# A change to a kernel

A Trainium2 kernel in raw Bass. Each change is traced through the code before it is run; then its result is given, and at the end why.

## The inputs

From the reference program:

~~~python
D_MODEL = 1024
BATCH = 1
SEQ = 512
DEPTH = 1
HEAD_DIM = 64
N_HEADS_NSA = 8
N_KV_NSA = 2
G_NSA = N_HEADS_NSA // N_KV_NSA
N_HEADS_SWA = 8
N_KV_SWA = 2
G_SWA = N_HEADS_SWA // N_KV_SWA
D_NSA = N_HEADS_NSA * HEAD_DIM
D_SWA = N_HEADS_SWA * HEAD_DIM
D_MIX = D_NSA + D_SWA
N_HEADS_TOTAL = N_HEADS_NSA + N_HEADS_SWA
KV_NSA = N_KV_NSA * HEAD_DIM
KV_SWA = N_KV_SWA * HEAD_DIM
N_NSA_BRANCHES = 3
IN_SPLITS = (D_NSA,) + (KV_NSA,) * (2 * N_NSA_BRANCHES) + (N_HEADS_NSA * N_NSA_BRANCHES, D_SWA, KV_SWA, KV_SWA)
N_IN = sum(IN_SPLITS)
CMP_LEN = 32
CMP_STRIDE = 16
CMP_HIDDEN = 256
SEL_LEN = 64
SEL_TOPK = 16
SEL_CHUNK = 64
NSA_WINDOW = 512
SWA_WINDOW = 128
BLOCK_Q = 128
N_EXPERTS = 16
N_GROUPS = 4
EXPERTS_PER_GROUP = N_EXPERTS // N_GROUPS
TOP_K = 2
D_EXPERT = 512
EPS = 1e-6
NEG_INF = -1e30
ATTN_SCALE = HEAD_DIM ** -0.5
kernel_name = 'hybrid_nsa_swa_sink_grouped_moe_adaln'
~~~

The reference program's inputs, by name, type and shape:

~~~text
x: float32 [1, 512, 1024]
c: float32 [1, 1024]
w_router: float32 [1024, 16]
ada_w: float32 [1, 1024, 6144]
ada_b: float32 [1, 6144]
norm1_g: float32 [1, 1024]
norm2_g: float32 [1, 1024]
w_in: float32 [1, 1024, 2072]
w_out: float32 [1, 1024, 1024]
nsa_q_gain: float32 [1, 64]
nsa_k_gain: float32 [1, 3, 64]
cmp_pos_k: float32 [1, 32, 64]
cmp_pos_v: float32 [1, 32, 64]
cmp_w1_k: float32 [1, 2048, 256]
cmp_w2_k: float32 [1, 256, 64]
cmp_w1_v: float32 [1, 2048, 256]
cmp_w2_v: float32 [1, 256, 64]
swa_q_gain: float32 [1, 64]
swa_k_gain: float32 [1, 64]
swa_sinks: float32 [1, 8]
beta_nsa: float32 [1, 512]
beta_swa: float32 [1, 512]
moe_w1: float32 [1, 16, 1024, 512]
moe_w3: float32 [1, 16, 1024, 512]
moe_w2: float32 [1, 16, 512, 1024]
~~~

## The kernel

This version passes the check below. Parts that the changes do not touch are left out, as marked.

~~~python
from contextlib import ExitStack
import concourse.bass as bass
from concourse import mybir
ALU = mybir.AluOpType
ACT = mybir.ActivationFunctionType
AX = mybir.AxisListType
F32 = mybir.dt.float32
BF16 = mybir.dt.bfloat16
I32 = mybir.dt.int32
U32 = mybir.dt.uint32
P = 128
T, D = 512, 1024
TT = T // P
KD = D // P
DH = 64
HN, HS, KV = 8, 8, 2
GQ = HN // KV
AUG = DH + 2
CMP_LEN, CMP_STRIDE, CMP_HID = 32, 16, 256
NC = (T - CMP_LEN) // CMP_STRIDE + 1
SWA_WINDOW = 128
NE, NG, EPG, DE = 16, 4, 4, 512
EPS = 1e-6
NEG = -1e30
C_QN, C_KC, C_VC, C_KSL, C_VSL, C_KW, C_VW, C_GATE, C_QS, C_KS, C_VS = (
# ... lines 26 to 29 left out
MAXB = (2 * T) // P + NE - 1
def decoder_layer(nc, x, c, w_router, ada_w, ada_b, norm1_g, norm2_g, w_in, w_out, nsa_q_gain, nsa_k_gain,
                  cmp_pos_k, cmp_pos_v, cmp_w1_k, cmp_w2_k, cmp_w1_v, cmp_w2_v, swa_q_gain, swa_k_gain,
                  swa_sinks, beta_nsa, beta_swa, moe_w1, moe_w3, moe_w2, out, taps=None):
# ... lines 34 to 36 left out
    with ctx:
        def sb(name, shape, dt=F32):
            return ctx.enter_context(nc.sbuf_tensor(name, shape, dt))
        def sem(name):
            return ctx.enter_context(nc.semaphore(name))
        x_sb = sb("x_sb", [P, TT, D])
        norm_x = sb("norm_x", [P, TT, D])
        featT = sb("featT", [P, KD, T])
        ring = sb("ring", [P, 2, 12288])
# ... lines 46 to 48 left out
        gate2_row = sb("gate2_row", [P, D])
# ... lines 50 to 59 left out
        ident = sb("ident", [P, P])
# ... lines 61 to 65 left out
        mod_col = sb("mod_col", [P, 4 * KD])
# ... lines 67 to 69 left out
        junk = stage[:, 0, 0:D]
        hstat = sb("hstat", [P, TT, N_R])
        hrstd = sb("hrstd", [P, TT, N_R])
        att = stage[:, :, :].rearrange("p b n -> p (b n)")
        def view(at, *shape):
            n = 1
            for d in shape:
                n *= d
            v = att[:, at[0]:at[0] + n]
            at[0] += n
            if len(shape) == 2:
                v = v.rearrange("p (a b) -> p a b", a=shape[0])
            if len(shape) == 3:
                v = v.rearrange("p (a b c) -> p a b c", a=shape[0], b=shape[1])
            return v
        at = [0]
        qhat = view(at, 2, TT, AUG)
        qT = view(at, 2, T)
        probs = view(at, 4, T)
        probsT = view(at, 2, T)
        zT = probs.rearrange("p a b -> p (a b)")[:, 0:2 * T].rearrange("p (a b) -> p a b", a=2)
        kchat = view(at, KV, AUG)
        assert at[0] <= 6144
# ... lines 93 to 106 left out
        squares = norm_x[:, :, :].rearrange("p i (c n) -> p (i c) n", c=2)
        cmpmask = sb("cmpmask", [P, TT, NC])
        causal = sb("causal", [P, P], BF16)
        before = sb("before", [P, P], BF16)
        allmask = sb("allmask", [P, P], BF16)
        tpos = sb("tpos", [P, TT])
        tpos_i = sb("tpos_i", [P, TT], I32)
        cpos = sb("cpos", [P, 1])
        cpos_i = sb("cpos_i", [P, 1], I32)
# ... lines 116 to 119 left out
        sums = sb("sums", [P, 4, 2])
        fac = sb("fac", [P, 4, 2])
        esink = sb("esink", [P, 4, 2])
        kcss = sb("kcss", [P, 4])
        cmp_w1 = ring[:, 0, 0:CMP_LEN * CMP_HID].rearrange("p (l n) -> p l n", l=CMP_LEN)
# ... lines 125 to 132 stand in the diff
        aff, first, second, gate, cand, aff2 = [view(at, TT, NE) for _ in range(6)]
        top1, top2, gscore, gsel, gcand = [view(at, TT, NG) for _ in range(5)]
        orstd = view(at, 2 * TT)
# ... lines 136 to 142 stand in the diff
        S2 = [ctx.enter_context(nc.psum_tensor(f"score{i}", [P, 2, 512], F32)) for i in range(2)]
        banks = [S2[0][:, 0, :], S2[0][:, 1, :], S2[1][:, 0, :], S2[1][:, 1, :]]
        banks += [ctx.enter_context(nc.psum_tensor(f"bank{i}", [P, 512], F32))[:, :] for i in range(4, 8)]
        s_small = sem("s_small")
        s_x = sem("s_x")
# ... lines 148 to 179 left out
        s_out = sem("s_out")
# ... lines 181 to 255 left out
        r_xh = sem("r_xh")
        r_tr = sem("r_tr")
        r_ev_a = sem("r_ev_a")
        r_ev_v = sem("r_ev_v")
        r_lg = sem("r_lg")
        r_lm = sem("r_lm")
# ... lines 262 to 275 stand in the diff
        ada_t = ada_w[0].rearrange("(k p) n -> k p n", p=P)
        win_t = w_in[0].rearrange("(k p) n -> p k n", p=P)
        def REST(eng, body, last=GQ):
            with eng.Fori(1, last) as i:
                body(i, False)
        KSRC = [(C_KSL, R_KSL, 2), (C_KW, R_KW, 3), (C_KS, R_KS, 5)]
        V_COL = {0: C_VSL, 1: C_VW, 2: C_VS}
        def swap_kv(cols, swapped):
            if swapped:
                return cols.rearrange("p (v s d) -> p s v d", v=KV, s=2)
            return cols.rearrange("p (s v d) -> p s v d", v=KV, s=2)
# ... lines 287 to 292 stand in the diff
            sp.dma_start(vrow[0:8, :], c.rearrange("a (r n) -> (a r) n", n=P)).then_inc(s_small, 16)
            sp.dma_start(vrow[8:16, :], norm1_g.rearrange("a (r n) -> (a r) n", n=P)).then_inc(s_small, 16)
            sp.dma_start(vrow[16:24, :], norm2_g.rearrange("a (r n) -> (a r) n", n=P)).then_inc(s_small, 16)
            for b in range(2):
                half = slice(b * GQ * DH, (b + 1) * GQ * DH)
                sp.dma_start(vrow[24:28, b * DH:(b + 1) * DH], beta_nsa[0, half].rearrange("(i d) -> i d", d=DH)).then_inc(s_small, 16)
                sp.dma_start(vrow[28:32, b * DH:(b + 1) * DH], beta_swa[0, half].rearrange("(i d) -> i d", d=DH)).then_inc(s_small, 16)
            sp.dma_start(pos_row[:, 0:DH], cmp_pos_k[0]).then_inc(s_small, 16)
            sp.dma_start(pos_row[:, DH:P], cmp_pos_v[0]).then_inc(s_small, 16)
            def load_ada(n):
                g, k = n // KD, n % KD
                if n >= 3:
                    sp.wait_ge(s_ada_used, n - 2)
                sp.dma_start(stage[:, n % 3, :], ada_t[k, :, g * 2048:(g + 1) * 2048]).then_inc(s_ada_w[n % 3], 16)
            for n in range(3):
                load_ada(n)
            sp.dma_start(x_sb[:], x_t).then_inc(s_x, 16)
            for n in range(3, KD):
                load_ada(n)
            for g, (c0, w) in enumerate(W_GROUPS[:3]):
                sp.dma_start(w_stage[:, g, :, 0:w], win_t[:, :, c0:c0 + w]).then_inc(s_win[g], 16)
            for n in range(KD, 3 * KD):
                load_ada(n)
            sp.wait_ge(s_pj, 5 * TT)
            for n, (w1, w2) in enumerate(((cmp_w1_k, cmp_w2_k), (cmp_w1_v, cmp_w2_v))):
# ... lines 318 to 323 stand in the diff
                    rows = w_out[0, g * 512 + b * 256:g * 512 + (b + 1) * 256, :]
                    sp.dma_start(w_out_sb[b * DH:(b + 1) * DH, 4 * g:4 * g + 4, :], rows.rearrange("(i d) n -> d i n", d=DH)).then_inc(s_wo, 16)
            def load_expert(e, b):
                for m, w in enumerate((moe_w1, moe_w3, moe_w2)):
                    sp.dma_start(exp_w[b][m], w[0, bass.ds(e, 1)].rearrange("a (k p) n -> p (a k) n", p=P)).then_inc(e_w[b], 16)
            sp.wait_ge(w_pv, 16)
# ... lines 330 to 347 stand in the diff
                step.n += 1
                ins.then_inc(s_act, 1)
                act.wait_ge(s_act, step.n)
            step.n = 0
            gains = [nsa_q_gain[0:1], nsa_k_gain[0, 0:1], nsa_k_gain[0, 1:2], nsa_k_gain[0, 2:3], swa_q_gain[0:1], swa_k_gain[0:1]]
            for n, g in enumerate(gains):
                act.dma_start(gain_row[n:n + 1, 0:DH], g).then_inc(s_small, 16)
            act.dma_start(sinks[:], swa_sinks.broadcast_to([P, HS])).then_inc(s_sinks, 16)
# ... lines 356 to 359 left out
            nc.scalar.activation(cond_e[:], vcol[:, 0:8], ACT.Exp, scale=-1.0).then_inc(s_ce, 1)
            act.wait_ge(s_x, 16)
            for i in range(TT):
                nc.scalar.activation(norm_x[:, i, :], x_sb[:, i, :], ACT.Square, accum_out=ssq[:, i:i + 1]).then_inc(s_ssq, 1)
            act.wait_ge(s_modc, 1)
            for k in range(1, KD, 2):
                act.wait_ge(s_tr, k + 1)
                nc.scalar.activation(featT[:, k, :], banks[k % 4][:], ACT.Identity, scale=mod_col[:, k:k + 1],
                                     bias=mod_col[:, 8 + k:9 + k]).then_inc(s_u_a, 1)
            for g, (c0, n) in enumerate(W_GROUPS):
                for i in range(1, TT, 2):
                    act.wait_ge(s_pj, g * TT + i + 1)
                    lo = 0
                    if g == 1:
                        lo = 2 * P
                        nc.scalar.activation(swap_kv(proj[:, i, C_KC:C_KC + lo], True), swap_kv(banks[4 + i][:, 0:lo], False), ACT.Copy)
                    nc.scalar.activation(proj[:, i, c0 + lo:c0 + n], banks[4 + i][:, lo:n], ACT.Copy).then_inc(s_pje_a, 1)
                act.wait_ge(s_pje_v, 2 * (g + 1))
                act.wait_ge(s_pje_a, 2 * (g + 1))
                at0, c1, w1 = [(0, C_QN, 512), (0, C_KSL, 128), (512, C_KW, 128), (2048, C_QS, 512), (1024, C_KS, 128)][g]
                if g == 1:
                    act.wait_ge(s_hred, 1)
                nc.scalar.activation(sqf[:, at0:at0 + TT * w1].rearrange("p (i n) -> p i n", i=TT), proj[:, :, c1:c1 + w1],
# ... lines 383 to 387 left out
            nc.scalar.activation(gates[:], proj[:, :, C_GATE:C_GATE + 3 * HN], ACT.Exp, scale=-1.0).then_inc(s_gexp, 1)
            for n in range(6):
                act.wait_ge(s_kt, n + 1)
                nc.scalar.activation(kT[0:AUG, n, :], banks[n % 2][0:AUG, :], ACT.Copy,
                                     scale=gain_col[:, KSRC[n // 2][2]:KSRC[n // 2][2] + 1]).then_inc(s_kT, 1)
            for n in range(2):
                act.wait_ge(s_zt, n + 1)
                nc.scalar.activation(zT[:, n, :], banks[2 + n][:], ACT.Copy).then_inc(s_zT, 1)
# ... lines 396 to 404 left out
            nc.scalar.activation(kcT[0:AUG, :, :], banks[6][0:AUG, 0:KV * NC].rearrange("p (a n) -> p a n", a=KV), ACT.Copy,
                                 scale=gain_col[:, 1:2]).then_inc(s_kcT, 1)
            def queries_T(i, b, qt, qT_sem, gain):
                act.wait_ge(qt, 2 * i + b + 1)
                nc.scalar.activation(qT[0:AUG, b, :], banks[7][0:AUG, :], ACT.Copy, scale=gain_col[:, gain:gain + 1]).then_inc(qT_sem, 1)
            def out_T(i, chunk, beta, sem):
                nc.scalar.activation(squares[:, bass.ds(i + chunk, 1), :].rearrange("p a n -> p (a n)"), banks[6][:], ACT.Square)
                nc.scalar.activation(featT[:, bass.ds(i + chunk, 1), :].rearrange("p a n -> p (a n)"), banks[6][:], ACT.Copy,
                                     scale=vcol[:, bass.ds(i + beta, 1)]).then_inc(sem, 1)
            def pT_out(g, q, fresh):
# ... lines 415 to 418 left out
                nc.scalar.activation(probsT[:, 1, 0:w], banks[5][:, 0:w], ACT.Copy).then_inc(n_pT_a, 1)
            def nsa(i, first):
                queries_T(i, 0, n_qt, n_qT, 0)
                queries_T(i, 1, n_qt, n_qT, 0)
                for u in range(8):
# ... lines 424 to 433 left out
                    for r in range(2):
                        ins = nc.scalar.activation(probs[:, 2 * b + r, 0:w], S2[b][:, r, 0:w], ACT.Exp,
                                                   bias=nmax[:, b, r:r + 1], accum_out=sums[:, b, r:r + 1])
# ... lines 437 to 441 left out
                    if u in (5, 6):
                        act.wait_ge(n_pct, 2 * i + u - 4)
                        nc.scalar.activation(pcT[0:NC, :], banks[7][0:NC, :], ACT.Copy).then_inc(n_pcT, 1)
# ... lines 445 to 450 left out
            def swa_evac(g, fresh):
# ... lines 452 to 454 left out
                nc.scalar.activation(probsT[:, 1, :], banks[5][:], ACT.Copy).then_inc(w_pT_a, 1)
            def swa(i, first):
                queries_T(i, 0, w_qt, w_qT, 4)
                queries_T(i, 1, w_qt, w_qT, 4)
                for u in range(4):
# ... lines 460 to 462 left out
                    for q in range(2):
                        nc.scalar.activation(probs[:, u, q * 2 * P:(q + 1) * 2 * P], banks[u][:, q * 2 * P:(q + 1) * 2 * P],
                                                   ACT.Exp, bias=nmax[:, u, q:q + 1], accum_out=sums[:, u, q:q + 1])
                    nc.scalar.activation(esink[:, u, :], nmax[:, u, 0:2], ACT.Exp,
                                         bias=sinks[:, bass.ds(i + GQ * (u % 2), 1)]).then_inc(w_p, 1)
# ... lines 468 to 477 left out
            def scaled(j):
# ... lines 479 to 481 left out
                nc.scalar.activation(o_tmp[:, j % 2, :], banks[2 * (j % 2)], ACT.Copy, scale=orstd[:, j // 2:j // 2 + 1]).then_inc(o_a, 1)
            def squares2(i):
                act.wait_ge(o_x, 2 * i + 2)
                nc.scalar.activation(junk2, x_sb[:, i, :], ACT.Square, accum_out=ssq2[:, i:i + 1]).then_inc(r_sq, 1)
                act.wait_ge(r_sq, i + 1)
            def u2_out(i):
                act.wait_ge(r_tr, i + 1)
                for k in range(4):
                    m = nc.scalar.activation(featT[:, 4 + k, i * P:(i + 1) * P], banks[5 + 2 * (i % 2)][:, k * P:(k + 1) * P],
                                             ACT.Identity, scale=mod_col[:, 20 + k:21 + k], bias=mod_col[:, 28 + k:29 + k])
# ... lines 492 to 496 left out
                if j % 2 == 1 and j >= 5:
                    u2_out((j - 5) // 2)
            squares2(3)
            u2_out(2)
# ... lines 501 to 518 stand in the diff
            nc.gpsimd.memset(acc[:, 0, :], 0.0).then_inc(s_acc0, 1)
            nc.gpsimd.memset(acc[:, 1, :], 0.0).then_inc(s_acc0, 1)
            nc.gpsimd.memset(ones[:], 1.0).then_inc(s_gp, 1)
            nc.gpsimd.memset(gain_row[:, DH:AUG], 1.0).then_inc(s_const, 1)
            nc.gpsimd.memset(minus_half[:], -0.5).then_inc(s_gp, 1)
            pool.wait_ge(s_gp, 3)
            nc.gpsimd.affine_select(out=ident[:], in_=ident[:], compare_op=ALU.not_equal, fill=1.0, base=0,
                                    pattern=[[-1, P]], channel_multiplier=1).then_inc(s_const, 1)
            pool.wait_ge(s_const, 2)
            nc.gpsimd.tensor_copy(identb[:], ident[:]).then_inc(s_const, 1)
# ... lines 529 to 534 left out
            nc.gpsimd.iota(tpos_i[:], pattern=[[P, TT]], base=0, channel_multiplier=1)
            nc.gpsimd.iota(cpos_i[:], pattern=[[0, 1]], base=CMP_LEN - 1, channel_multiplier=CMP_STRIDE).then_inc(s_poolc, 1)
            pool.wait_ge(s_poolc, 1)
            nc.gpsimd.affine_select(out=causal[:], in_=causal[:], compare_op=ALU.is_ge, fill=NEG, base=0,
                                    pattern=[[-1, P]], channel_multiplier=1)
            nc.gpsimd.affine_select(out=before[:], in_=before[:], compare_op=ALU.is_gt, fill=NEG, base=0,
                                    pattern=[[1, P]], channel_multiplier=-1)
            nc.gpsimd.affine_select(out=cmpmask[:], in_=cmpmask[:], compare_op=ALU.is_ge, fill=NEG, base=1 - CMP_LEN,
                                    pattern=[[P, TT], [-CMP_STRIDE, NC]], channel_multiplier=1)
            nc.gpsimd.affine_select(out=rowok[:], in_=rowok[:], compare_op=ALU.is_ge, fill=0.0, base=1 - CMP_LEN,
                                    pattern=[[P, TT]], channel_multiplier=1)
# ... lines 546 to 548 left out
            for h in range(HN + HS):
                slope = (slopes_nsa + slopes_swa)[h]
                nc.gpsimd.memset(augq[:, h, :, 0], slope)
                ins = nc.gpsimd.tensor_scalar(augq[:, h, :, 1], tpos[:], -slope, None, ALU.mult)
# ... lines 553 to 562 left out
            pool.wait_ge(s_hms, 1)
            nc.gpsimd.tensor_tensor(hrstd[:].rearrange("p i r -> p (i r)"), hrstd[:].rearrange("p i r -> p (i r)"),
                                    minus_half[:], ALU.pow).then_inc(s_hrs, 1)
            pool.wait_ge(s_kcms, 1)
            nc.gpsimd.tensor_tensor(kcss[0:NC, 0:2], kcss[0:NC, 0:2], minus_half[0:NC, 0:2], ALU.pow).then_inc(s_kcrs, 1)
# ... lines 568 to 578 stand in the diff
                step.n += 1
                ins.then_inc(s_dve, 1)
                dve.wait_ge(s_dve, step.n)
            step.n = 0
            dve.wait_ge(s_small_t, 1)
# ... lines 584 to 587 left out
            step(nc.vector.tensor_scalar(cond_e[:], cond_e[:], 1.0, None, ALU.add))
            step(nc.vector.reciprocal(cond_e[:], cond_e[:]))
            step(nc.vector.tensor_tensor(cond[:], cond_e[:], vcol[:, 0:8], ALU.mult))
            def ada(n):
                g, k = n // KD, n % KD
# ... lines 593 to 600 left out
                nc.vector.scalar_tensor_tensor(out=acc[:, g % 2, :], in0=stage[:, n % 3, :], scalar=cond[:, k:k + 1],
                                               in1=acc[:, g % 2, :], op0=ALU.mult, op1=ALU.add).then_inc(s_ada_used, 1)
# ... lines 603 to 605 left out
            nc.vector.tensor_scalar(rstd[:], ssq[:], 1.0 / D, EPS, ALU.mult, ALU.add).then_inc(s_ms, 1)
            dve.wait_ge(s_rs, 1)
            for i in range(TT):
                nc.vector.tensor_scalar(norm_x[:, i, :], x_sb[:, i, :], rstd[:, i:i + 1], None, ALU.mult).then_inc(s_nx, 1)
            for n in range(4, KD):
                ada(n)
            dve.wait_ge(s_mod, 1)
            nc.vector.scalar_tensor_tensor(out=mod_col[:, 0:8], in0=banks[7][:, 8:16], scalar=1.0, in1=vcol[:, 8:16],
                                           op0=ALU.add, op1=ALU.mult)
            nc.vector.tensor_copy(mod_col[:, 8:16], banks[7][:, 0:8]).then_inc(s_modc, 1)
            dve.wait_ge(s_modc, 1)
            for k in range(0, KD, 2):
                dve.wait_ge(s_tr, k + 1)
                nc.vector.tensor_scalar(featT[:, k, :], banks[k % 4][:], mod_col[:, k:k + 1], mod_col[:, 8 + k:9 + k],
                                        ALU.mult, ALU.add).then_inc(s_u_v, 1)
            n = KD
            for g, (c0, w) in enumerate(W_GROUPS):
                for i in range(0, TT, 2):
                    dve.wait_ge(s_pj, g * TT + i + 1)
                    lo = 0
                    if g == 1:
                        lo = 2 * P
                        nc.vector.tensor_copy(swap_kv(proj[:, i, C_KC:C_KC + lo], True), swap_kv(banks[4 + i][:, 0:lo], False))
                    nc.vector.tensor_copy(proj[:, i, c0 + lo:c0 + w], banks[4 + i][:, lo:w]).then_inc(s_pje_v, 1)
                    if i == 0 and g > 0:
                        dve.wait_ge(s_sq, g)
                        at0, r0, nh = [(0, R_QN, 8), (0, R_KSL, 2), (512, R_KW, 2), (2048, R_QS, 8)][g - 1]
                        nc.vector.tensor_reduce(hstat[:, :, r0:r0 + nh], sq_heads(at0, nh), AX.X, ALU.add).then_inc(s_hred, 1)
                    for _ in range(2):
                        if n < 3 * KD:
                            ada(n)
                            n += 1
                            if n == 2 * KD:
# ... lines 639 to 641 left out
                                nc.vector.tensor_copy(mod_col[:, 24:32], banks[2][:, 0:8]).then_inc(s_modc, 1)
                            if n == 3 * KD:
# ... lines 644 to 646 left out
                                nc.vector.scalar_tensor_tensor(
                                    out=mod_col[:, 16:24], in0=banks[2][:, 0:8], scalar=1.0, in1=vcol[:, 16:24],
                                    op0=ALU.add, op1=ALU.mult).then_inc(s_modc, 1)
            dve.wait_ge(s_sq, 5)
            nc.vector.tensor_reduce(hstat[:, :, R_KS:R_KS + 2], sq_heads(1024, 2), AX.X, ALU.add).then_inc(s_hred, 1)
            dve.wait_ge(s_hred, 5)
            nc.vector.tensor_scalar(hrstd[:], hstat[:], 1.0 / DH, EPS, ALU.mult, ALU.add).then_inc(s_hms, 1)
# ... lines 654 to 661 left out
            g4 = gates[:].rearrange("p i (h b) -> p i h b", b=3)
            step(nc.vector.tensor_tensor(g4[:, :, :, 0], g4[:, :, :, 0], rowok[:].unsqueeze(2).broadcast_to([P, TT, HN]), ALU.mult))
            dve.wait_ge(s_hrs, 1)
            for n in range(6):
# ... lines 666 to 669 left out
                nc.vector.tensor_tensor(khat[:, n % 2, :, 0:DH], proj[:, :, c0 + v * DH:c0 + (v + 1) * DH],
                                        hrstd[:, :, r0 + v:r0 + v + 1].broadcast_to([P, TT, DH]), ALU.mult).then_inc(s_khat, 1)
            dve.wait_ge(s_zT, 2)
            for v in range(KV):
                win = zT[:, v, 0:NC * CMP_STRIDE].rearrange("p (n l) -> p l n", l=CMP_STRIDE)
                win2 = zT[:, v, CMP_STRIDE:CMP_STRIDE + NC * CMP_STRIDE].rearrange("p (n l) -> p l n", l=CMP_STRIDE)
                for half, w in ((0, win), (1, win2)):
                    lo = half * CMP_STRIDE
                    ins = nc.vector.tensor_tensor(blk[:, lo:lo + CMP_STRIDE, v * NC:(v + 1) * NC], w,
# ... lines 679 to 686 left out
            nc.vector.tensor_scalar(kcss[0:NC, 0:2], kcss[0:NC, 0:2], 1.0 / DH, EPS, ALU.mult, ALU.add).then_inc(s_kcms, 1)
# ... lines 688 to 699 left out
            def chain(ins, sem, base):
                chain.n += 1
                ins.then_inc(sem, 1)
                dve.wait_ge(sem, base + chain.n)
# ... lines 704 to 720 left out
            PER_NSA, PER_SWA = 22, 12
            def nsa(i, first):
                chain.n = 0
                base = PER_NSA * i
                for u in range(8):
                    b, q = u % 2, u // 2
                    w = P * (q + 1)
                    if u == 2:
# ... lines 729 to 733 left out
                        nc.vector.tensor_tensor(scm[:].rearrange("p b i n -> p (b i) n"), scm[:].rearrange("p b i n -> p (b i) n"),
                                                cmax[:].rearrange("p b i -> p (b i)").unsqueeze(2).broadcast_to([P, 2 * TT, NC]),
                                                ALU.add).then_inc(n_scx, 1)
                    dve.wait_ge(n_s, 8 * i + u + 1)
                    nc.vector.tensor_reduce(nmax[:, b, 0:2], S2[b][:, :, 0:w], AX.X, ALU.max, negate=True).then_inc(n_m, 1)
# ... lines 739 to 742 left out
                    if u == 4:
# ... lines 744 to 746 left out
                        for c2 in range(2):
                            ins = nc.vector.tensor_tensor(cfac[:, c2, :], cfac[:, c2, :], gate_cols(i, c2, 0, 1).rearrange(
                                "p i a -> p (i a)"), ALU.mult)
                        chain(ins, n_chain, base)
                        nc.vector.tensor_tensor(ecm[:].rearrange("p b i n -> p (b i) n"), ecm[:].rearrange("p b i n -> p (b i) n"),
                                                cfac[:].rearrange("p b i -> p (b i)").unsqueeze(2).broadcast_to([P, 2 * TT, NC]),
                                                ALU.mult).then_inc(n_ew, 1)
# ... lines 754 to 778 left out
            def swa_evac(g, u, fresh):
# ... lines 780 to 782 left out
                lo = P if u < 2 else 0
                nc.vector.tensor_copy(probsT[:, 0, lo:512], banks[4][:, lo:512]).then_inc(w_pT_v, 1)
            def swa(i, first):
                chain.n = 0
                base = PER_SWA * i
                for u in range(4):
# ... lines 789 to 792 left out
                    nc.vector.tensor_scalar(nmax[:, u, 0:2], nmax[:, u, 0:2], sinks[:, bass.ds(i + GQ * b, 1)], -1.0,
                                            ALU.max, ALU.mult).then_inc(w_m, 1)
# ... lines 795 to 811 left out
            for n in range(1, 4):
                nc.vector.tensor_tensor(squares[:, 4, :], squares[:, 4, :], squares[:, 4 + n, :], ALU.add).then_inc(o_sq, 1)
                dve.wait_ge(o_sq, 2 * n - 1)
                nc.vector.tensor_tensor(squares[:, 0, :], squares[:, 0, :], squares[:, n, :], ALU.add).then_inc(o_sq, 1)
                dve.wait_ge(o_sq, 2 * n)
            dve.wait_ge(o_ssq, 1)
            nc.vector.tensor_scalar(orstd, banks[7][:, 0:2 * TT], 1.0 / 512, EPS, ALU.mult, ALU.add).then_inc(o_ms, 1)
            dve.wait_ge(o_rs, 1)
            chain.n = 0
            def residual1(j):
                i, h = j // 2, slice((j % 2) * 512, (j % 2 + 1) * 512)
                dve.wait_ge(o_a, j + 1)
                t = o_tmp[:, j % 2, :]
                chain(nc.vector.scalar_tensor_tensor(out=t, in0=banks[2 * (j % 2) + 1], scalar=orstd[:, TT + i:TT + i + 1], in1=t,
                                                     op0=ALU.mult, op1=ALU.add), r_chain, 0)
                chain(nc.vector.tensor_tensor(t, t, gate1_row[:, h], ALU.mult), r_chain, 0)
                nc.vector.tensor_tensor(x_sb[:, i, h], x_sb[:, i, h], t, ALU.add).then_inc(o_x, 1)
            def norm2(i):
                dve.wait_ge(r_sq, i + 1)
                nc.vector.tensor_scalar(rstd2[:, i:i + 1], ssq2[:, i:i + 1], 1.0 / D, EPS, ALU.mult, ALU.add).then_inc(r_ms, 1)
                dve.wait_ge(r_rs, i + 1)
                dve.wait_ge(o_x, 2 * i + 2)
                nc.vector.tensor_scalar(norm_x[:, i, :], x_sb[:, i, :], rstd2[:, i:i + 1], None, ALU.mult).then_inc(r_xh, 1)
            def u2_out(i):
                dve.wait_ge(r_tr, i + 1)
                for k in range(4):
                    m = nc.vector.tensor_scalar(featT[:, k, i * P:(i + 1) * P], banks[4 + 2 * (i % 2)][:, k * P:(k + 1) * P],
                                                mod_col[:, 16 + k:17 + k], mod_col[:, 24 + k:25 + k], ALU.mult, ALU.add)
# ... lines 840 to 849 left out
            def ch(ins):
                chain(ins, r_chain, 0)
            def g4(v):
                return v.rearrange("p i (g e) -> p (i g) e", e=EPG)
            def flat(v):
                return v.rearrange("p i g -> p (i g)")
            def over(v, n):
                return v.unsqueeze(2).broadcast_to([P, v.shape[1], n])
            dve.wait_ge(r_lg, TT)
            dve.wait_ge(s_desc, 1)
            lg = banks[0][:, 0:TT * NE].rearrange("p (i e) -> p i e", i=TT)
            ch(nc.vector.tensor_reduce(lmax, lg, AX.X, ALU.max, negate=True))
            nc.vector.tensor_tensor(aff, lg, over(lmax, NE), ALU.add).then_inc(r_lm, 1)
            dve.wait_ge(r_ex, 1)
            ch(nc.vector.tensor_reduce(lsum, aff, AX.X, ALU.add))
            ch(nc.vector.reciprocal(lsum, lsum))
            ch(nc.vector.tensor_tensor(aff, aff, over(lsum, NE), ALU.mult))
            def first_max(onehot, scores, best, work, count):
                ch(nc.vector.tensor_reduce(best, scores, AX.X, ALU.max))
                ch(nc.vector.tensor_tensor(work, scores, over(best, EPG), ALU.is_equal))
                ch(nc.vector.tensor_tensor(work, work, descend.unsqueeze(1).broadcast_to([P, count, EPG]), ALU.mult))
                ch(nc.vector.tensor_reduce(flat(cmax4)[:, 0:count], work, AX.X, ALU.max))
                ch(nc.vector.tensor_tensor(onehot, work, over(flat(cmax4)[:, 0:count], EPG), ALU.is_equal))
            first_max(g4(first), g4(aff), flat(top1), g4(cand), TT * NG)
            ch(nc.vector.scalar_tensor_tensor(out=aff2, in0=first, scalar=-4.0, in1=aff, op0=ALU.mult, op1=ALU.add))
# ... lines 875 to 916 stand in the diff
            pe.wait_ge(s_small, N_SMALL)
            nc.tensor.transpose(banks[0][:, 0:32], vrow[0:32, :], ident[0:32, 0:32])
            nc.tensor.transpose(banks[1][0:AUG, 0:6], gain_row[:, :], ident[0:6, 0:6])
            nc.tensor.transpose(banks[2][:, 0:CMP_LEN], pos_row[:, :], ident[0:CMP_LEN, 0:CMP_LEN]).then_inc(s_small_t, 1)
            pe.wait_ge(s_cols, 1)
            pe.wait_ge(s_nx, TT)
            def x_transposes(k):
                if k >= 4:
                    pe.wait_ge(s_u_v if k % 2 == 0 else s_u_a, k // 2 - 1)
                for i in range(TT):
                    m = nc.tensor.transpose(banks[k % 4][:, i * P:(i + 1) * P], norm_x[:, i, k * P:(k + 1) * P], ident[:])
# ... lines 928 to 930 left out
            pe.wait_ge(s_ada_used, KD)
# ... lines 932 to 934 left out
            for k in range(4, KD):
                x_transposes(k)
            pe.wait_ge(s_u_v, KD // 2)
            pe.wait_ge(s_u_a, KD // 2)
            def project(g, i):
# ... lines 940 to 944 left out
                elif i == 3:
                    pe.wait_ge(s_modc, 1)
                for k in range(KD):
                    m = nc.tensor.matmul(banks[4 + i][:, 0:n], featT[:, k, i * P:(i + 1) * P], w_stage[:, g % 3, k, 0:n],
                                         start=(k == 0), stop=(k == KD - 1))
# ... lines 950 to 1144 left out
            def out_project(j):
                i, h = j // 2, slice((j % 2) * 512, (j % 2 + 1) * 512)
                if j >= 2:
                    pe.wait_ge(o_x, j - 1)
                for k in range(KD):
                    m = nc.tensor.matmul(banks[2 * (j % 2) + k // 4], featT[:, k, i * P:(i + 1) * P], w_out_sb[:, k, h],
                                         start=(k % 4 == 0), stop=(k % 4 == 3))
                m.then_inc(o_pj, 1)
            def x_hat_T(i):
                pe.wait_ge(r_xh, i + 1)
# ... lines 1155 to 1159 left out
                for k in range(KD):
                    m = nc.tensor.transpose(banks[4 + 2 * (i % 2) + k // 4][:, (k % 4) * P:(k % 4 + 1) * P], norm_x[:, i, k * P:(k + 1) * P],
                                            ident[:])
                m.then_inc(r_tr, 1)
            def logits(i):
                pe.wait_ge(r_ev_a, i + 1)
                pe.wait_ge(r_ev_v, i + 1)
                for k in range(KD):
                    m = nc.tensor.matmul(banks[0][:, i * NE:(i + 1) * NE], featT[:, k, i * P:(i + 1) * P], wr[:, k, :],
                                         start=(k == 0), stop=(k == KD - 1))
# ... lines 1170 to 1174 left out
            pe.wait_ge(s_wr, 16)
            pe.wait_ge(o_x, 2 * TT)
            logits(0)
            x_hat_T(2)
            logits(1)
# ... lines 1180 to 1212 stand in the diff
def kernel(**inputs):
    import numpy as _np
    import concourse.bacc as _bacc
    from concourse import mybir as _mybir
    from concourse.bass_utils import run_bass_kernel_spmd as _run
    nc = _bacc.Bacc("TRN2", target_bir_lowering=False, num_devices=1)
    arrays, args = {}, []
    for name in _INS:
        a = _np.ascontiguousarray(inputs[name])
        arrays[f"in_{name}"] = a
        args.append(nc.dram_tensor(f"in_{name}", a.shape, _mybir.dt.from_np(a.dtype), kind="ExternalInput").ap())
    args.append(nc.dram_tensor("out_dram", (1, T, D), F32, kind="ExternalOutput").ap())
# ... lines 1225 to 1227 left out
~~~

## The check

Each version is built for the chip and then run in the instruction-level simulator with its race detector on. The run must end, and the outputs must be finite and agree with the reference within bounds. A version can fail by a data race, a semaphore race, a deadlock, NaN or inf, wrong values, a read of memory that it has not written, or a refusal by the build. The simulator fills memory that was never written with NaN and refuses most reads of bytes that still belong to an earlier tile. The race detector takes semaphore waits and drains, with what follows from them, as order. Queue order serves between TensorE's matmuls and transposes, except in the row-tile case below; on another engine it does not order a compute instruction's write after an earlier compute instruction's read, whatever the distance. It also counts as data races, when nothing orders them, two engines on one PSUM bank and 32-partition quadrant, reads included; two matmuls from different row tiles of one tiling mode into one bank and quadrant; and two Pool instructions in which different Q7 cores both read or both write the same 16 partitions, the cores being counted from each operand's start partition. A wait on an engine's compute instruction covers its earlier compute instructions. Most reads of SBUF or PSUM bytes last written under another tensor's name are refused, padding included.

## Change 1, to the kernel above

~~~diff
--- before.py
+++ after.py
@@ -125,8 +125,10 @@
         cmp_w2 = ring[:, 0, 8192:8192 + 4 * DH].rearrange("p (a n) -> p a n", a=4)
         w_out_sb = ring[:, 0, 0:KD * D].rearrange("p (k n) -> p k n", k=KD)
         sqf = norm_x[:, :, :].rearrange("p i n -> p (i n)")
-        hT = att[:, 0:DE * TT].rearrange("p (f n) -> p f n", f=TT)
-        silu = att[:, 2048:3072].rearrange("p (b n) -> p b n", b=2)
+        silu = att[:, 0:DE]
+        hmid = att[:, DE:2 * DE]
+        hT = att[:, 2 * DE:3 * DE].rearrange("p (f n) -> p f n", f=DE // P)
+        gsm = att[:, 2048:2048 + (NE + 1) * NE].rearrange("p (e f) -> p e f", e=NE + 1)
         o_tmp = att[:, 3072:4096].rearrange("p (b n) -> p b n", b=2)
         junk2 = att[:, 4096:5120]
         at = [5120]
@@ -136,7 +138,24 @@
         ssq2, rstd2, lmax, lsum, gmax, wsum = [view(at, TT) for _ in range(6)]
         descend = view(at, EPG)
         cmax4 = view(at, TT, NG)
-        y = norm_x
+        tri16 = view(at, NE + 1, NE)
+        gsf = view(at, NE + 1)
+        nb = view(at, NE)
+        posf = view(at, 2 * TT)
+        wab = view(at, 2 * TT)
+        assert at[0] <= 6144
+        mcount = sb("mcount", [P, TT * NE], BF16)
+        tri_b = sb("tri_b", [P, P], BF16)
+        ones_b = sb("ones_b", [P, P], BF16)
+        zeros_f = sb("zeros_f", [P, 2 * P])
+        idx = sb("idx", [P, 2 * TT], U32)
+        block_start = sb("block_start", [1, NE + 1], I32)
+        blkbuf = featT[:, :, :].rearrange("p k n -> p (k n)")
+        xg = blkbuf[:, 0:D]
+        xgT = blkbuf[:, D:2 * D].rearrange("p (k n) -> p k n", k=KD)
+        y_sb = blkbuf[:, 2 * D:3 * D]
+        yab = ring[:, :, 0:TT * D].rearrange("p b (i n) -> p b i n", i=TT)
+        xs = nc.dram_tensor("expert_rows", ((MAXB + 2) * P, D), F32, kind="Internal").ap()
         wr = sb("wr", [P, KD, NE])
         exp_w = [[ring[:, b, m * 4096:(m + 1) * 4096].rearrange("p (k n) -> p k n", k=(KD, KD, DE // P)[m]) for m in range(3)]
                  for b in (1, 0)]
@@ -262,14 +281,30 @@
         r_ex = sem("r_ex")
         r_chain = sem("r_chain")
         r_gate = sem("r_gate")
-        e_pj = sem("e_pj")
-        e_si = sem("e_si")
-        e_h = sem("e_h")
-        e_py = sem("e_py")
-        e_ya = sem("e_ya")
         e_w0 = sem("e_w0")
         e_w1 = sem("e_w1")
         o_fin = sem("o_fin")
+        r_cnt = sem("r_cnt")
+        r_rank = sem("r_rank")
+        t_gs = sem("t_gs")
+        t_idx = sem("t_idx")
+        t_const = sem("t_const")
+        t_zero = sem("t_zero")
+        s_rows = sem("s_rows")
+        s_scat = sem("s_scat")
+        s_xg = sem("s_xg")
+        m_h1 = sem("m_h1")
+        m_h3 = sem("m_h3")
+        m_si = sem("m_si")
+        m_h = sem("m_h")
+        m_xt = sem("m_xt")
+        m_xa = sem("m_xa")
+        m_xv = sem("m_xv")
+        m_ht = sem("m_ht")
+        m_hT = sem("m_hT")
+        m_y = sem("m_y")
+        m_ye = sem("m_ye")
+        c_g = sem("c_g")
         e_w = [e_w0, e_w1]
         out_t = out[0].rearrange("(i p) d -> p i d", p=P)
         x_t = x[0].rearrange("(i p) d -> p i d", p=P)
@@ -287,6 +322,11 @@
         def sq_heads(at0, nh):
             return sqf[:, at0:at0 + TT * nh * DH].rearrange("p (i h d) -> p i h d", i=TT, h=nh)
         block = ctx.enter_context(nc.Block())
+        N_ZERO = MAXB + 2
+        def blocks_of(eng, e):
+            lo = eng.value_load(block_start[0:1, bass.ds(e, 1)], min_val=0, max_val=MAXB)
+            hi = eng.value_load(block_start[0:1, bass.ds(e + 1, 1)], min_val=1, max_val=MAXB)
+            return lo, hi
         N_SMALL = 16 * (9 + 6)
         @block.sync
         def _(sp):
@@ -318,6 +358,10 @@
                 sp.dma_start(cmp_w1[n * DH:(n + 1) * DH, :, :], w1[0].rearrange("(l d) n -> d l n", d=DH)).then_inc(s_cw, 16)
                 sp.dma_start(cmp_w2[:, 2 * n:2 * n + 2, :], w2[0].rearrange("(b p) n -> p b n", p=P)).then_inc(s_cw, 16)
             sp.dma_start(wr[:], w_router.rearrange("(k p) n -> p k n", p=P)).then_inc(s_wr, 16)
+            sp.wait_ge(t_zero, 1)
+            for g in range(N_ZERO):
+                sp.dma_start(xs[g * P:(g + 1) * P, :].rearrange("p (a n) -> p a n", n=2 * P),
+                             zeros_f[:].unsqueeze(1).broadcast_to([P, D // (2 * P), 2 * P])).then_inc(s_rows, 16)
             sp.wait_ge(s_kcv, 1)
             for g in range(2):
                 for b in range(2):
@@ -330,18 +374,21 @@
             load_expert(0, 0)
             sp.wait_ge(o_pj, 2 * TT)
             load_expert(1, 1)
-            with sp.Fori(1, NE // 2) as n:
+            sp.wait_ge(t_gs, 1)
+            def store_outputs(e):
+                with sp.Fori(*blocks_of(sp, e)) as g:
+                    sp.wait_ge(m_ye, g + 1)
+                    sp.dma_start(xs[bass.ds(g * P, P), :], y_sb).then_inc(s_rows, 16)
+            with sp.Fori(0, NE // 2 - 1) as n:
                 for b in range(2):
-                    sp.wait_ge(e_py, n * 16 + (8 * b - 8))
-                    load_expert(n * 2 + b, b)
-            for i in range(2 * TT):
+                    store_outputs(n * 2 + b)
+                    load_expert(n * 2 + (b + 2), b)
+            for b in range(2):
+                store_outputs(NE - 2 + b)
+            for i in range(TT):
                 sp.wait_ge(o_fin, i + 1)
-                sp.dma_start(out_t[:, i // 2, (i % 2) * 512:(i % 2 + 1) * 512], y[:, i // 2, (i % 2) * 512:(i % 2 + 1) * 512]).then_inc(s_out, 16)
-            sp.wait_ge(s_out, 16 * 2 * TT)
-            if taps:
-                sp.dma_start(taps['t_x2'].rearrange("(i p) n -> p i n", p=P), x_sb[:]).then_inc(s_out, 16)
-                sp.dma_start(taps['t_aff'].rearrange("(i p) n -> p i n", p=P), aff).then_inc(s_out, 16)
-                sp.wait_ge(s_out, 16 * 2 * TT + 32)
+                sp.dma_start(out_t[:, i, :], x_sb[:, i, :]).then_inc(s_out, 16)
+            sp.wait_ge(s_out, 16 * TT)
         @block.scalar
         def _(act):
             def step(ins):
@@ -501,18 +548,33 @@
             u2_out(3)
             act.wait_ge(r_lm, 1)
             nc.scalar.activation(aff, aff, ACT.Exp).then_inc(r_ex, 1)
-            def hidden(e, f, first):
-                act.wait_ge(e_pj, e * 4 + (f + 1))
-                if not (first and f < 2):
-                    act.wait_ge(e_h, e * 4 + (f - 1))
-                nc.scalar.activation(silu[:, f % 2, :], banks[2 * (f % 2)], ACT.Silu).then_inc(e_si, 1)
-            for b in range(2):
-                for f in range(4):
-                    hidden(b, f, b == 0)
-            with act.Fori(1, NE // 2) as n:
-                for b in range(2):
-                    for f in range(4):
-                        hidden(n * 2 + b, f, False)
+            def xg_load(g):
+                act.dma_start(xg, xs[bass.ds(g * P, P), :]).then_inc(s_xg, 16)
+            def xg_T(g):
+                for k in range(4):
+                    m = nc.scalar.activation(xgT[:, 4 + k, :], banks[5][:, k * P:(k + 1) * P], ACT.Identity,
+                                             scale=mod_col[:, 20 + k:21 + k], bias=mod_col[:, 28 + k:29 + k])
+                m.then_inc(m_xa, 1)
+            act.wait_ge(s_scat, 16 * 2 * TT)
+            xg_load(0)
+            act.wait_ge(m_xt, 1)
+            xg_T(0)
+            xg_load(1)
+            def expert(e):
+                with act.Fori(*blocks_of(act, e)) as g:
+                    act.wait_ge(m_h1, g + 1)
+                    nc.scalar.activation(silu, banks[0], ACT.Silu).then_inc(m_si, 1)
+                    act.wait_ge(m_ht, g + 1)
+                    nc.scalar.activation(hT, banks[6].rearrange("p (f n) -> p f n", f=DE // P), ACT.Copy).then_inc(m_hT, 1)
+                    act.wait_ge(m_xt, g + 2)
+                    xg_T(g + 1)
+                    xg_load(g + 2)
+            act.wait_ge(t_gs, 1)
+            with act.Fori(0, NE) as e:
+                expert(e)
+            total = act.value_load(block_start[0:1, NE:NE + 1], min_val=NE, max_val=MAXB)
+            act.wait_ge(s_xg, total * 16 + 32)
+            nc.scalar.activation(ssq2, ssq2, ACT.Copy)
         @block.gpsimd
         def _(pool):
             nc.gpsimd.memset(ident[:], 0.0).then_inc(s_gp, 1)
@@ -568,11 +630,34 @@
             for k in range(EPG):
                 ins = nc.gpsimd.memset(descend[:, k:k + 1], float(EPG - k))
             ins.then_inc(s_desc, 1)
+            nc.gpsimd.memset(zeros_f[:], 0.0).then_inc(t_zero, 1)
+            nc.gpsimd.memset(ones_b[:], 1.0)
+            nc.gpsimd.memset(tri_b[:], 1.0)
+            nc.gpsimd.memset(tri16, 1.0).then_inc(t_const, 1)
+            pool.wait_ge(t_const, 1)
+            nc.gpsimd.affine_select(out=tri_b[:], in_=tri_b[:], compare_op=ALU.is_gt, fill=0.0, base=0,
+                                    pattern=[[1, P]], channel_multiplier=-1)
+            nc.gpsimd.affine_select(out=tri16, in_=tri16, compare_op=ALU.is_gt, fill=0.0, base=0,
+                                    pattern=[[1, NE + 1], [-1, NE]], channel_multiplier=0).then_inc(t_const, 1)
             pool.wait_ge(o_ms, 1)
             nc.gpsimd.tensor_tensor(orstd, orstd, minus_half[:, 0:2 * TT], ALU.pow).then_inc(o_rs, 1)
             for i in range(TT):
                 pool.wait_ge(r_ms, i + 1)
                 nc.gpsimd.tensor_tensor(rstd2[:, i:i + 1], rstd2[:, i:i + 1], minus_half[:, 0:1], ALU.pow).then_inc(r_rs, 1)
+            pool.wait_ge(s_rows, 16 * N_ZERO)
+            pool.wait_ge(t_idx, 1)
+            pool.wait_ge(r_xh, TT)
+            for n in range(2 * TT):
+                pool.indirect_dma_start(out=xs, out_offset=bass.IndirectOffsetOnAxis(ap=idx[:, n:n + 1], axis=0),
+                                        in_=norm_x[:, n % TT, :], in_offset=None).then_inc(s_scat, 16)
+            total = pool.value_load(block_start[0:1, NE:NE + 1], min_val=NE, max_val=MAXB)
+            pool.wait_ge(s_rows, total * 16 + 16 * N_ZERO)
+            nc.gpsimd.tensor_tensor(descend, descend, descend, ALU.mult)
+            for i in range(TT):
+                for b in range(2):
+                    pool.indirect_dma_start(out=yab[:, b, i, :], out_offset=None, in_=xs,
+                                            in_offset=bass.IndirectOffsetOnAxis(ap=idx[:, b * TT + i:b * TT + i + 1], axis=0)
+                                            ).then_inc(c_g, 16)
         @block.vector
         def _(dve):
             def step(ins):
@@ -875,42 +960,58 @@
             first_max(g4(second), g4(aff2), flat(top2), g4(cand), TT * NG)
             ch(nc.vector.tensor_tensor(gscore, top1, top2, ALU.add))
             first_max(gsel, gscore, gmax, gcand, TT)
-            ch(nc.vector.tensor_tensor(gcand, gscore, gsel, ALU.mult))
-            ch(nc.vector.tensor_reduce(wsum, gcand, AX.X, ALU.add))
+            for b, t in enumerate((top1, top2)):
+                ch(nc.vector.tensor_tensor(t, t, gsel, ALU.mult))
+                ch(nc.vector.tensor_reduce(wab[:, b * TT:(b + 1) * TT], t, AX.X, ALU.add))
+            ch(nc.vector.tensor_tensor(wsum, wab[:, 0:TT], wab[:, TT:2 * TT], ALU.add))
             ch(nc.vector.reciprocal(wsum, wsum))
-            ch(nc.vector.tensor_tensor(top1, top1, gsel, ALU.mult))
-            ch(nc.vector.tensor_tensor(top2, top2, gsel, ALU.mult))
-            ch(nc.vector.tensor_tensor(g4(first), g4(first), over(flat(top1), EPG), ALU.mult))
-            ch(nc.vector.tensor_tensor(g4(second), g4(second), over(flat(top2), EPG), ALU.mult))
-            ch(nc.vector.tensor_tensor(gate, first, second, ALU.add))
-            ch(nc.vector.tensor_tensor(gate, gate, over(wsum, NE), ALU.mult))
-            def expert(e, first):
-                for f in range(4):
-                    dve.wait_ge(e_si, e * 4 + (f + 1))
-                    if f == 0 and not first:
-                        dve.wait_ge(e_py, e * 8)
-                    nc.vector.tensor_tensor(hT[:, f, :], silu[:, f % 2, :], banks[2 * (f % 2) + 1], ALU.mult).then_inc(e_h, 1)
-                for j in range(8):
-                    i, h = j // 2, slice((j % 2) * 512, (j % 2 + 1) * 512)
-                    dve.wait_ge(e_py, e * 8 + (j + 1))
-                    b = banks[4 + j % 4]
-                    g = gate[:, i, bass.ds(e, 1)]
-                    if first:
-                        nc.vector.tensor_scalar(y[:, i, h], b, g, None, ALU.mult).then_inc(e_ya, 1)
-                    else:
-                        dve.wait_ge(e_ya, e * 8 + (j - 7))
-                        nc.vector.scalar_tensor_tensor(out=y[:, i, h], in0=b, scalar=g, in1=y[:, i, h], op0=ALU.mult,
-                                                       op1=ALU.add).then_inc(e_ya, 1)
-            expert(0, True)
-            expert(1, False)
-            with dve.Fori(1, NE // 2) as n:
-                for b in range(2):
-                    expert(n * 2 + b, False)
-            for j in range(2 * TT):
-                i, h = j // 2, slice((j % 2) * 512, (j % 2 + 1) * 512)
-                dve.wait_ge(e_ya, 8 * NE - 7 + j)
-                ch(nc.vector.tensor_tensor(y[:, i, h], y[:, i, h], gate2_row[:, h], ALU.mult))
-                nc.vector.tensor_tensor(y[:, i, h], y[:, i, h], x_sb[:, i, h], ALU.add).then_inc(o_fin, 1)
+            for b in range(2):
+                ch(nc.vector.tensor_tensor(wab[:, b * TT:(b + 1) * TT], wab[:, b * TT:(b + 1) * TT], wsum, ALU.mult))
+            ch(nc.vector.tensor_tensor(g4(first), g4(first), over(flat(gsel), EPG), ALU.mult))
+            ch(nc.vector.tensor_tensor(g4(second), g4(second), over(flat(gsel), EPG), ALU.mult))
+            nc.vector.tensor_tensor(mcount[:], flat(first), flat(second), ALU.add).then_inc(r_cnt, 1)
+            dve.wait_ge(r_rank, 1)
+            dve.wait_ge(t_const, 2)
+            tot = banks[1][:, TT * NE:TT * NE + NE]
+            ch(nc.vector.tensor_scalar(nb, tot, float(P), 1.0, ALU.is_gt, ALU.add))
+            for m in (2, 3):
+                ch(nc.vector.scalar_tensor_tensor(out=nb, in0=tot, scalar=float(m * P), in1=nb, op0=ALU.is_gt, op1=ALU.add))
+            ch(nc.vector.tensor_tensor(gsm, tri16, nb.unsqueeze(1).broadcast_to([P, NE + 1, NE]), ALU.mult))
+            ch(nc.vector.tensor_reduce(gsf, gsm, AX.X, ALU.add))
+            nc.vector.tensor_copy(block_start[:], gsf[0:1, :]).then_inc(t_gs, 1)
+            ch(nc.vector.scalar_tensor_tensor(out=aff2, in0=gsf[:, 0:NE].unsqueeze(1).broadcast_to([P, TT, NE]), scalar=float(P),
+                                              in1=banks[1][:, 0:TT * NE].rearrange("p (i e) -> p i e", i=TT), op0=ALU.mult, op1=ALU.add))
+            for b, t in enumerate((first, second)):
+                ch(nc.vector.tensor_tensor(t, t, aff2, ALU.mult))
+                ch(nc.vector.tensor_reduce(posf[:, b * TT:(b + 1) * TT], t, AX.X, ALU.add))
+            nc.vector.tensor_copy(idx[:], posf).then_inc(t_idx, 1)
+            def xg_T(g):
+                dve.wait_ge(m_xt, g + 1)
+                for k in range(4):
+                    m = nc.vector.tensor_scalar(xgT[:, k, :], banks[4][:, k * P:(k + 1) * P], mod_col[:, 16 + k:17 + k],
+                                                mod_col[:, 24 + k:25 + k], ALU.mult, ALU.add)
+                m.then_inc(m_xv, 1)
+            def expert(e):
+                with dve.Fori(*blocks_of(dve, e)) as g:
+                    dve.wait_ge(m_h3, g + 1)
+                    dve.wait_ge(m_si, g + 1)
+                    nc.vector.tensor_tensor(hmid, silu, banks[1], ALU.mult).then_inc(m_h, 1)
+                    xg_T(g + 1)
+                    dve.wait_ge(s_rows, g * 16 + 16 * N_ZERO)
+                    for n in range(2):
+                        dve.wait_ge(m_y, g * 2 + (n + 1))
+                        m = nc.vector.tensor_tensor(y_sb[:, n * 512:(n + 1) * 512], banks[2 + n], gate2_row[:, n * 512:(n + 1) * 512], ALU.mult)
+                    m.then_inc(m_ye, 1)
+            xg_T(0)
+            dve.wait_ge(t_gs, 1)
+            with dve.Fori(0, NE) as e:
+                expert(e)
+            for i in range(TT):
+                dve.wait_ge(c_g, 16 * 2 * TT)
+                ch(nc.vector.scalar_tensor_tensor(out=x_sb[:, i, :], in0=yab[:, 0, i, :], scalar=wab[:, i:i + 1], in1=x_sb[:, i, :],
+                                                  op0=ALU.mult, op1=ALU.add))
+                nc.vector.scalar_tensor_tensor(out=x_sb[:, i, :], in0=yab[:, 1, i, :], scalar=wab[:, TT + i:TT + i + 1],
+                                               in1=x_sb[:, i, :], op0=ALU.mult, op1=ALU.add).then_inc(o_fin, 1)
         @block.tensor
         def _(pe):
             pe.wait_ge(s_const, 3)
@@ -1180,33 +1281,47 @@
             x_hat_T(3)
             logits(2)
             logits(3)
-            def expert(e, b, n, first):
-                pe.wait_ge(e_w[b], 48 if n is None else n * 48 + 48)
+            pe.wait_ge(r_cnt, 1)
+            pe.wait_ge(t_const, 2)
+            for i in range(TT + 1):
+                o = slice(i * NE, (i + 1) * NE)
+                for j in range(i):
+                    m = nc.tensor.matmul(banks[1][:, o], ones_b[:], mcount[:, j * NE:(j + 1) * NE], start=(j == 0),
+                                         stop=(i == TT and j == TT - 1))
+                if i < TT:
+                    m = nc.tensor.matmul(banks[1][:, o], tri_b[:], mcount[:, o], start=(i == 0), stop=True)
+            m.then_inc(r_rank, 1)
+            def xg_T(g):
+                pe.wait_ge(s_xg, g * 16 + 16)
+                for k in range(KD):
+                    m = nc.tensor.transpose(banks[4 + k // 4][:, (k % 4) * P:(k % 4 + 1) * P], xg[:, k * P:(k + 1) * P], ident[:])
+                m.then_inc(m_xt, 1)
+            def expert(e, b, n):
                 w1, w3, w2 = exp_w[b]
-                for f in range(4):
-                    if not (first and f < 2):
-                        pe.wait_ge(e_h, e * 4 + (f - 1))
-                    elif f == 0:
-                        pe.wait_ge(r_ex, 1)
-                    for m, w in enumerate((w1, w3)):
+                with pe.Fori(*blocks_of(pe, e)) as g:
+                    pe.wait_ge(e_w[b], n * 48 + 48)
+                    pe.wait_ge(m_xa, g + 1)
+                    pe.wait_ge(m_xv, g + 1)
+                    for m, (w, done) in enumerate(((w1, m_h1), (w3, m_h3))):
                         for k in range(KD):
-                            mm = nc.tensor.matmul(banks[2 * (f % 2) + m], w[:, k, f * P:(f + 1) * P], featT[:, k, :],
-                                                  start=(k == 0), stop=(k == KD - 1))
-                    mm.then_inc(e_pj, 1)
-                for j in range(8):
-                    i, h = j // 2, slice((j % 2) * 512, (j % 2 + 1) * 512)
-                    if j == 0:
-                        pe.wait_ge(e_h, e * 4 + 4)
-                    if not (first and j < 4):
-                        pe.wait_ge(e_ya, e * 8 + (j - 3))
-                    for f in range(4):
-                        mm = nc.tensor.matmul(banks[4 + j % 4], hT[:, f, i * P:(i + 1) * P], w2[:, f, h], start=(f == 0), stop=(f == 3))
-                    mm.then_inc(e_py, 1)
-            expert(0, 0, None, True)
-            expert(1, 1, None, False)
-            with pe.Fori(1, NE // 2) as n:
+                            mm = nc.tensor.matmul(banks[m], xgT[:, k, :], w[:, k, :], start=(k == 0), stop=(k == KD - 1))
+                        mm.then_inc(done, 1)
+                    xg_T(g + 1)
+                    pe.wait_ge(m_h, g + 1)
+                    for f in range(DE // P):
+                        mm = nc.tensor.transpose(banks[6][:, f * P:(f + 1) * P], hmid[:, f * P:(f + 1) * P], ident[:])
+                    mm.then_inc(m_ht, 1)
+                    pe.wait_ge(m_hT, g + 1)
+                    for n in range(2):
+                        for f in range(DE // P):
+                            mm = nc.tensor.matmul(banks[2 + n], hT[:, f, :], w2[:, f, n * 512:(n + 1) * 512], start=(f == 0),
+                                                  stop=(f == DE // P - 1))
+                        mm.then_inc(m_y, 1)
+            xg_T(0)
+            pe.wait_ge(t_gs, 1)
+            with pe.Fori(0, NE // 2) as n:
                 for b in range(2):
-                    expert(n * 2 + b, b, n, False)
+                    expert(n * 2 + b, b, n)
 _INS = ['x', 'c', 'w_router', 'ada_w', 'ada_b', 'norm1_g', 'norm2_g', 'w_in', 'w_out', 'nsa_q_gain', 'nsa_k_gain',
         'cmp_pos_k', 'cmp_pos_v', 'cmp_w1_k', 'cmp_w2_k', 'cmp_w1_v', 'cmp_w2_v', 'swa_q_gain', 'swa_k_gain',
         'swa_sinks', 'beta_nsa', 'beta_swa', 'moe_w1', 'moe_w3', 'moe_w2']
~~~

### Trace

1. Hunks in diff order.
- Views: `silu`, `hmid`, `hT`, `gsm` move inside `att`. `tri16`, `gsf`, `nb`, `posf`, `wab` follow `cmax4`. New tensors are `mcount`, `tri_b`, `ones_b`, `zeros_f`, `idx`, `block_start`. `featT` becomes `xg`/`xgT`/`y_sb`, `ring` becomes `yab`, and `xs` is in DRAM.
- Semaphores: five `e_*` go, 21 arrive. `blocks_of` loads loop bounds.
- SP: 25 zero DMAs, per-block stores, expert prefetch, output from `x_sb`.
- ACT: block loads, Silu, evacuation of banks 5 and 6.
- Pool: constants, scatter, gather.
- DVE: routing positions, `hmid`, bank 4, `y_sb`, final sum.
- PE: ranks in bank 1, then the block loop over banks 0-6.

2. Space in `att`: from 5120, six views of 64 give 5504, five of 16 give 5584, `orstd` 5592, six of 4 give 5616, `descend` 5620, `cmax4` 5636, `tri16` (272) 5908, `gsf` 5925, `nb` 5941, `posf` and `wab` 5957. This is below 6144. New tensors add under 2 KiB per partition; the full SBUF total cannot be formed.

3. Pool writes `tri16` early, after `s_kcms`. Is 5636-5908 still in use then? The attention views end at 528+1024+2048+1024+132 = 4756. Ada slot 2 covers 4096-6143, but DVE issues the `s_kcms` instruction after all 24 `ada` calls, so those loads and reads are over. Lines 93 to 106 are left out; no printed view reaches here.

4. Constants: `wait_ge(t_const, 1)` covers the earlier Pool memsets of `tri_b`, `ones_b`, `zeros_f`. The selects keep column > partition in `tri_b`, and e > f in `tri16`; `t_const` reaches 2. PE and DVE both wait for 2. SP waits `t_zero`; its cmp weight loads, on which `s_kcms` rests, come earlier in its queue, so no cycle forms.

5. Ranks in bank 1. i=0: one `tri_b` matmul, start. i=1: j=0 starts, then `tri_b` adds. The Trainium skill's PSUM page says that a start clears the bits of the whole bank, not its data. Does it spoil finished columns? Columns 0-15 receive no further matmul, so their data stays. i=3 runs three ones products and one triangle; i=4 runs four, giving totals in 64-79. Each group closes before the next opens. Bank 1's last reader, `residual1`, lies behind PE's `wait_ge(o_x, 2 * TT)`.

6. Block counts: `nb` is 1 + (tot>128) + (tot>256) + (tot>384). A token picks an expert at most once, so tot is at most 512 and four blocks suffice. The sum is at most 16 plus floor((1024-k)/128) for k nonempty experts, hence 23 = MAXB. `gsf` is the exclusive sum, and entry 16 is the total. Positions are block start times 128 plus rank. `first` and `second` are masked by `gsel` before `mcount`, so each row carries one 1 per choice. bf16 holds 0 and 1 exactly.

7. DVE hazards in routing: each dependent operation goes through `ch`. `mcount` is not chained, yet `first` and `second` are overwritten later. `wait_ge(r_rank, 1)` follows PE's `wait_ge(r_cnt, 1)`, so those reads are complete. `aff2` takes one PSUM input, `in1`, which is legal. `idx` copies chained `posf`.

8. Does PE overwrite bank 1 while DVE still reads ranks? `t_gs` comes before the `aff2` read, so that wait alone would not do. PE also needs `m_xv` >= 1, and `xg_T(0)` on DVE stands after the `aff2` read. Closed there.

9. Scatter: Pool waits `s_rows` 400 = 25*16, `t_idx`, and all of `r_xh`. Column n = b*4+i takes `norm_x` tile n%4 = i, matching `posf`. Rows are distinct. ACT waits 128 = 8*16 before loading. Rows are unmodulated x-hat; `mod_col` is applied after the block transpose.

10. Block loop, g=0. ACT loads 0, waits `m_xt` 1, evacuates bank 5, loads 1. PE sees `m_xa` and `m_xv` at 1, writes banks 0 and 1, then transposes block 1 after `s_xg` 32. ACT's Silu gives `m_si` 1; DVE makes `hmid`, `m_h` 1; PE fills bank 6; ACT copies `hT`; PE fills 2 and 3. ACT next waits `m_xt` 2 and DVE the same; both are behind completed h matmuls, so `xgT` is free. No wait points back at itself.

11. Middle trip, g=5. Silu at ACT overwrites what DVE read for g=4: ACT passed `m_ht` 5, which follows `m_h` 5. `hmid` is rewritten after `m_h3` 6, later on PE than its transposes. PE refills banks 2 and 3 after `m_h` 6, which on DVE follows the y evacuation of g=4. Bank 6 is refilled after `m_hT` 5. Banks 4 and 5 are refilled after `m_xa` 6 and `m_xv` 6. While DVE reads bank 2, PE writes bank 3.

12. `y_sb` at g needs store g-1 landed: `s_rows` must be 400+16g, and store g cannot be issued before `m_ye` g+1, so no later DMA can fill the count. Likewise `xg_load(g+2)` starts only after PE saw load g+1 complete, one at a time on `s_xg`.

13. Last trip, total=23: g=22 loads block 24, rows to 3200, the size of `xs`; blocks 23 and 24 are zeros. ACT's final wait is 23*16+32 = 400 = 25 loads. That agrees.

14. Weights: `Fori(0, 7)` loads 2..15, each after the previous user's `m_ye`. PE waits n*48+48. Does `for n in range(2)` spoil that n? It rebinds the local after the wait has been emitted, and each `expert` call receives its own n. Harmless.

15. `featT` reuse: load 0 follows scatter, then `t_idx`, then `r_rank`, after all logits on PE. Its bytes keep one tensor name. `block_start` is loaded by SP, ACT, DVE and PE behind `t_gs`, and by Pool behind the later `t_idx`.

16. Finish: Pool waits 400+16*total, so all stores have landed and PE has finished with `ring` before gathers write `yab`. `descend` is rewritten after DVE's reads, by `t_idx`. DVE waits the full 128 of `c_g`, chains the first sum, and `o_fin` releases each stored tile. `gate2_row` is applied to `y_sb`, and `wab` carries the normalised weights. The writer of `gate2_row` is left out; its read moves from the end to the first block.

17. Weighing: no fault was found. The riskiest new access is the bank 1 reuse at the first h3 matmul, closed by `pe.wait_ge(m_xv, g + 1)`. The remaining doubt is the builder's handling of runtime loop bounds and the left-out lines around `gate2_row`. The forecast is a pass.

Verdict before the run: it passes the check (chance of passing: 80 in 100).

### Result

The version passed the check.

## Why change 1 passed

A near version failed with a semaphore race:

~~~text
SemaphoreRace: The program ends on core 0 but no engine of the core is ordered after these semaphore increments. Wait for each on core 0 before the program ends (a plain Pool drain also waits for Pool's own DMAs):
  semaphore $234 s_xg: Activation (I-861) (incremented it to 288)
~~~

From that version to this one:

~~~diff
--- before.py
+++ after.py
@@ -573,4 +573,7 @@
             with act.Fori(0, NE) as e:
                 expert(e)
+            total = act.value_load(block_start[0:1, NE:NE + 1], min_val=NE, max_val=MAXB)
+            act.wait_ge(s_xg, total * 16 + 32)
+            nc.scalar.activation(ssq2, ssq2, ACT.Copy)
         @block.gpsimd
         def _(pool):
@@ -650,5 +653,5 @@
             total = pool.value_load(block_start[0:1, NE:NE + 1], min_val=NE, max_val=MAXB)
             pool.wait_ge(s_rows, total * 16 + 16 * N_ZERO)
-            nc.gpsimd.memset(descend, 0.0)
+            nc.gpsimd.tensor_tensor(descend, descend, descend, ALU.mult)
             for i in range(TT):
                 for b in range(2):
@@ -1296,7 +1299,6 @@
             def expert(e, b, n):
                 w1, w3, w2 = exp_w[b]
-                lo, hi = blocks_of(pe, e)
-                pe.wait_ge(e_w[b], n * 48 + 48)
-                with pe.Fori(lo, hi) as g:
+                with pe.Fori(*blocks_of(pe, e)) as g:
+                    pe.wait_ge(e_w[b], n * 48 + 48)
                     pe.wait_ge(m_xa, g + 1)
                     pe.wait_ge(m_xv, g + 1)
~~~

The easiest place to break is the end of the ACT queue. `xg_load(0)`, `xg_load(1)` and then one `xg_load(g + 2)` per trip issue total + 2 loads, each adding 16 to `s_xg`. PE's last `xg_T(g + 1)`, at g = total - 1, waits only for total*16 + 16, so no printed PE wait covers the last load. The near version had nothing else for it. Its message names an Activation increment of `s_xg` to 288: 18 loads, hence total = 16 in that run, where PE's last wait is 272.

This version adds `act.wait_ge(s_xg, total * 16 + 32)`, which is exactly 288 there, followed by `nc.scalar.activation(ssq2, ssq2, ACT.Copy)`, likely so that an instruction carries the wait. The deciding rule comes from the message: some engine of the core must be ordered after each DMA's increment before the program ends.

Inside the loop, `act.wait_ge(m_xt, g + 2)` keeps one load in flight on `s_xg`, and PE passes a load only at its full count. This agrees with the DMA page of the Trainium skill, where only the full 16 means that the data landed.

On a chip. No chip run of this version is shown, and a pass in the simulator leaves that open.

The trace in hindsight. The forecast was right. Step 13 decided it: its count for total = 23, 23*16+32 = 400 = 25 loads, is correct, and the run's case is 16*16+32 = 288 = 18 loads. It checked the number but did not say that PE's waits stop one load short, so the rule about increments left open at the end went unnamed. The `att` sum of 5957, the 21 semaphores, the 23-block bound and the bank handovers recount correctly. Steps 3 and 16 touched left-out lines (other `att` views, the writer of `gate2_row`). The pass settles the doubts about runtime loop bounds and `gate2_row` for this input; total = 23 was not run.

To carry over. When a loop with a runtime trip count prefetches DMAs ahead, compare the number issued with the highest count that any engine waits for, and check that the last, unused prefetch is also awaited before the program ends.
